# A change to a kernel

A Trainium2 kernel in raw Bass for eight cores. Each change is traced through the code before it is run; then its result is given, and at the end why.

## The inputs

From the reference program:

~~~python
D_MODEL = 1024
BATCH = 8
SEQ = 2048
DEPTH = 4
GRID_W = 64
CTX_LEN = 256
N_MIXERS = 3
Q_BLOCK = 128
ROPE_THETA = 10000.0
LN_EPS = 1e-5
RMS_EPS = 1e-6
NEG_INF = -1e30
A_HEADS = 8
A_KV_HEADS = 2
A_HEAD_DIM = 128
B_HEADS = 16
B_KV_HEADS = 4
B_HEAD_DIM = 64
WINDOW = 128
C_HEADS = 8
C_HEAD_DIM = 64
N_GROUPS = 4
EXPERTS_PER_GROUP = 8
EXPERT_FF = 512
TOP_K = 2
N_A = (DEPTH + 2) // 3
N_B = (DEPTH + 1) // 3
N_C = DEPTH // 3
DEEPNORM_ALPHA = (2.0 * DEPTH) ** 0.25
DEEPNORM_BETA = (8.0 * DEPTH) ** -0.25
kernel_name = 'hybrid_diffusion_backbone'
def setup_inputs(seed: int = 0) -> dict:
    key = jax.random.key(seed)
    ks = iter(jax.random.split(key, 32))
    D = D_MODEL
    def nrm(shape, scale):
        return jax.random.normal(next(ks), shape, jnp.float32) * scale
    a_qkv = (A_HEADS + 2 * A_KV_HEADS) * A_HEAD_DIM
    b_qkv = (B_HEADS + 2 * B_KV_HEADS) * B_HEAD_DIM
    c_qkv = 3 * 2 * C_HEADS * C_HEAD_DIM
    n_exp = N_GROUPS * EXPERTS_PER_GROUP
    return {
        'x': nrm((BATCH, SEQ, D), 1.0),
        'c': nrm((BATCH, D), 1.0),
        'ctx': nrm((BATCH, CTX_LEN, D), 1.0),
        'c_ctx': nrm((D,), 1.0),
        'w_mod': nrm((DEPTH, D, 6 * D), 0.5 * D ** -0.5),
        'b_mod': nrm((DEPTH, 6 * D), 0.02),
        'ln_gain': 1.0 + nrm((DEPTH, 2, D), 0.02),
        'ln_bias': nrm((DEPTH, 2, D), 0.02),
        'a_w_qkv': nrm((N_A, D, a_qkv), D ** -0.5),
        'a_q_gain': 1.0 + nrm((N_A, A_HEAD_DIM), 0.02),
        'a_k_gain': 1.0 + nrm((N_A, A_HEAD_DIM), 0.02),
        'a_w_o': nrm((N_A, A_HEADS * A_HEAD_DIM, D), DEEPNORM_BETA * (A_HEADS * A_HEAD_DIM) ** -0.5),
        'b_w_qkv': nrm((N_B, D, b_qkv), D ** -0.5),
        'b_sink': nrm((N_B, B_HEADS), 0.5),
        'b_w_o': nrm((N_B, B_HEADS * B_HEAD_DIM, D), DEEPNORM_BETA * (B_HEADS * B_HEAD_DIM) ** -0.5),
        'c_w_qkv': nrm((N_C, D, c_qkv), D ** -0.5),
        'c_lam_q1': nrm((N_C, C_HEAD_DIM), 0.1),
        'c_lam_k1': nrm((N_C, C_HEAD_DIM), 0.1),
        'c_lam_q2': nrm((N_C, C_HEAD_DIM), 0.1),
        'c_lam_k2': nrm((N_C, C_HEAD_DIM), 0.1),
        'c_subln_gain': 1.0 + nrm((N_C, 2 * C_HEAD_DIM), 0.02),
        'c_w_o': nrm((N_C, 2 * C_HEADS * C_HEAD_DIM, D), DEEPNORM_BETA * (2 * C_HEADS * C_HEAD_DIM) ** -0.5),
        'moe_w_group': nrm((DEPTH, D, N_GROUPS), D ** -0.5),
        'moe_b_group': nrm((DEPTH, N_GROUPS), 0.01),
        'moe_w_expert': nrm((DEPTH, D, n_exp), D ** -0.5),
        'moe_b_expert': nrm((DEPTH, n_exp), 0.01),
        'moe_w_gate': nrm((DEPTH, N_GROUPS, EXPERTS_PER_GROUP, D, EXPERT_FF), D ** -0.5),
        'moe_w_up': nrm((DEPTH, N_GROUPS, EXPERTS_PER_GROUP, D, EXPERT_FF), D ** -0.5),
        'moe_w_down': nrm((DEPTH, N_GROUPS, EXPERTS_PER_GROUP, EXPERT_FF, D), DEEPNORM_BETA * EXPERT_FF ** -0.5),
    }
~~~

## The kernel

This version passes the check below. Parts that the changes do not touch are left out, as marked.

~~~python
import contextlib
import itertools
import math
import numpy as np
import concourse.bass as bass
import concourse.mybir as mybir
from concourse.bass_utils import run_bass_kernel_spmd
F32 = mybir.dt.float32
BF16 = mybir.dt.bfloat16
I32 = mybir.dt.int32
AF = mybir.ActivationFunctionType
ALU = mybir.AluOpType
AX = mybir.AxisListType
D = 1024
SEQ = 2048
NCTX = 256
NT = SEQ + NCTX
NTILE = NT // 128
DEPTH = 4
ALPHA = (2.0 * DEPTH) ** 0.25
LN_EPS = 1e-5
RMS_EPS = 1e-6
# ... lines 23 to 35 stand in the diff
        self.ring = ring
        self.reg = None
        self.eng = eng
        self.fn = fn
        self.deps = deps
        self.dma = dma
# ... lines 42 to 45 left out
        self.bg = False
class Prog:
    ENGS = ("pe", "act", "dve", "pool", "sp")
# ... lines 49 to 57 left out
    def add(self, eng, fn, r=(), w=(), dma=False, bg=False, ring=None):
# ... lines 59 to 72 left out
        ring = ring or eng
        op = _Op(eng, fn, deps, dma, idx, ring)
        op.bg = bg
# ... lines 76 to 97 left out
    def pe(self, fn, r=(), w=()):
        return self.add("pe", fn, r, w)
    def act(self, fn, r=(), w=()):
        return self.add("act", fn, r, w)
    def dve(self, fn, r=(), w=()):
        return self.add("dve", fn, r, w)
    def pool(self, fn, r=(), w=()):
        return self.add("pool", fn, r, w)
    def dma(self, eng, fn, r=(), w=(), bg=False, ring=None):
        return self.add(eng, fn, r, w, dma=True, bg=bg, ring=ring)
    def emit(self):
# ... lines 109 to 124 left out
        for op in ops:
            if op.dma:
# ... lines 127 to 129 left out
                op.dsem = (op.ring, n % rl)
# ... lines 131 to 139 left out
        with contextlib.ExitStack() as es:
            csem = {e: es.enter_context(nc.semaphore("s_" + e)) for e in self.ENGS}
            dsem = {}
            for e in dcount:
                for k in range(min(ring_len(e), dcount[e])):
                    dsem[(e, k)] = es.enter_context(nc.semaphore("d_%s_%d" % (e, k)))
# ... lines 146 to 212 left out
            def _(eng):
                run("pe", eng)
            @block.scalar
            def _(eng):
                run("act", eng)
            @block.vector
            def _(eng):
                run("dve", eng)
            @block.gpsimd
            def _(eng):
                run("pool", eng)
            @block.sync
            def _(eng):
                run("sp", eng)
def _consts():
# ... lines 228 to 238 left out
    def tab(hd):
        nf = hd // 4
        t = np.arange(SEQ)
        row = (t // 64).astype(np.float32)
# ... lines 243 to 272 left out
INPUT_SHAPES = {
# ... lines 274 to 284 left out
def build_nc(n_layers=DEPTH):
    nc = bass.Bass("TRN2", target_bir_lowering=False)
    I = {k: nc.dram_tensor(k, v, F32, kind="ExternalInput").ap() for k, v in INPUT_SHAPES.items()}
    out = nc.dram_tensor("out", [SEQ, D], F32, kind="ExternalOutput").ap()
    xs = nc.dram_tensor("xs_scr", [NT, D], F32, kind="Internal").ap()
    md = nc.dram_tensor("md_scr", [4, 2, 6 * D], F32, kind="Internal").ap()
    hd_ = nc.dram_tensor("h_scr", [NT, D], BF16, kind="Internal").ap()
    ys = nc.dram_tensor("y_scr", [MAXB * 128, D], F32, kind="Internal").ap()
    wc = [nc.dram_tensor("wc_scr%d" % k, [32, 128, WSLOT], BF16, kind="Internal").ap() for k in range(n_layers)]
    base = [16512]
    def alloc(name, shape, dt, off=None):
        nbytes = int(np.prod(shape[1:])) * (2 if dt == BF16 else 4)
        if off is None:
            off = base[0]
            base[0] += (nbytes + 63) // 64 * 64
        return nc.alloc_sbuf_tensor_at(name, shape, dt, offset=off)
# ... lines 301 to 307 left out
    modT = alloc("modT", [128, 8, 8], F32)
    small = alloc("small", [128, 64], F32)
    esb = alloc("esb", [128, 16], F32)
    lnp = alloc("lnp", [128, 2, D], F32)
    gb = alloc("gb", [128, 2, D], F32)
    wr = alloc("wr", [128, 8, 36], F32)
    brb = alloc("brb", [128, 36], F32)
# ... lines 315 to 319 left out
    btab = alloc("btab", [1, 68, 4], I32)
    rscr = alloc("rscr", [128, 64], F32)
    onesF = alloc("onesF", [1, 128], F32)
    W0 = base[0]
    KB = 1024
# ... lines 325 to 329 left out
    lamv = alloc("lamv", [128, 4, 64], F32, W0 + 66 * KB)
    zt = alloc("zt", [128, D], F32, W0 + 67 * KB)
    wv = alloc("wv", [128, 8, 512], BF16, W0 + 58 * KB)
    hT = alloc("hT", [128, 8, NT], BF16, W0 + 72 * KB)
    qT = alloc("qT", [128, 8, NT], BF16, W0 + 108 * KB)
    wbuf = alloc("wbuf", [128, NSLOT * WSLOT], BF16, W0)
# ... lines 336 to 340 left out
    M0 = W0 + 144 * KB
    wring = [alloc("wring%d" % i, [128, 8, 128], BF16, M0 + 2 * KB * i) for i in range(4)]
    w_o = alloc("w_o", [128, 8, D], BF16, M0)
    hF = [alloc("hF%d" % i, [128, D], F32, W0 + 72 * KB + 4 * KB * i) for i in range(2)]
    hB = [alloc("hB%d" % i, [128, 8, 128], BF16, W0 + 80 * KB + 2 * KB * i) for i in range(2)]
    Lall = alloc("Lall", [128, NTILE, 36], F32, M0 + 28 * KB)
    xg = [alloc("xg%d" % i, [128, D], BF16, M0 + 2 * KB * i) for i in range(4)]
    xT = [alloc("xT%d" % i, [128, 8, 128], BF16, M0 + 8 * KB + 2 * KB * i) for i in range(2)]
    sil = [alloc("sil%d" % i, [128, 512], F32, M0 + 12 * KB + 2 * KB * i) for i in range(2)]
    hid = [alloc("hid%d" % i, [128, 4, 128], BF16, M0 + 16 * KB + KB * i) for i in range(2)]
    hidT = [alloc("hidT%d" % i, [128, 4, 128], BF16, M0 + 18 * KB + KB * i) for i in range(2)]
    yo = [alloc("yo%d" % i, [128, D], F32, M0 + 20 * KB + 4 * KB * i) for i in range(2)]
    rA = [alloc("rA%d" % i, [128, NTILE, 32], F32, M0 + 2304 * i) for i in range(6)]
    rB = [alloc("rB%d" % i, [128, NTILE], F32, M0 + 6 * 2304 + 128 * i) for i in range(16)]
    rC = [alloc("rC%d" % i, [128, 32, NTILE], F32, M0 + 16 * KB + 2304 * i) for i in range(2)]
    rI = [alloc("rI%d" % i, [128, 2, NTILE], I32, M0 + 21 * KB + 256 * i) for i in range(4)]
    rE = [alloc("rE%d" % i, [128, 32], F32, M0 + 22 * KB + 128 * i) for i in range(8)]
    bM = alloc("bM", [128, NTILE, 32], BF16, M0 + 23 * KB)
    rG = alloc("rG", [128, 5, NTILE, 4], F32, M0 + 24 * KB + 512)
    assert NSLOT * WSLOT * 2 <= 120 * KB
    ohr = alloc("ohr", [128, 2 * NTILE, 128], BF16, W0 + 120 * KB)
    ohq = alloc("ohq", [128, 2 * NTILE, MAXB], BF16, W0 + 120 * KB + 9216)
    ohx = alloc("ohx", [128, 2 * NTILE, 2, MAXB], BF16, W0 + 120 * KB + 9216 + 4864)
    S = [alloc("S%d" % i, [128, 512], F32, M0 + 18 * KB + 2 * KB * i) for i in range(4)]
# ... lines 365 to 371 stand in the diff
    m_sb = alloc("m_sb", [2, 6 * D], F32, W0 + 32 * KB)
    bm = alloc("bm", [2, 6 * D], F32, W0 + 56 * KB)
    psall = nc.alloc_psum_tensor("psall", [128, 4096], F32)
    ps = [psall[:, i * 512:(i + 1) * 512] for i in range(8)]
    PS = ["ps%d" % i for i in range(8)]
    P = Prog(nc)
    P.dma("sp", lambda e: e.dma_start(out=identF[:], in_=I["k_ident"]), w=["identF"])
    P.dma("pool", lambda e: e.dma_start(out=rt128[:], in_=I["k_rt128"]), w=["rt128"])
    P.dma("pool", lambda e: e.dma_start(out=rt64[:], in_=I["k_rt64"]), w=["rt64"])
    P.dve(lambda e: e.memset(ones_bf[:], 1.0), w=["ones_bf"])
    P.dve(lambda e: e.memset(onesF[:], 1.0), w=["onesF"])
    P.dma("sp", lambda e: e.dma_start(out=aux[:], in_=I["k_aux"]), w=["aux"])
    P.dma("pool", lambda e: e.dma_start(out=ltri[:], in_=I["k_aux"][:, 128:256]), w=["ltri"])
    P.dma("pool", lambda e: e.dma_start(out=identB[:], in_=I["k_ident"]), w=["identB"])
    P.dma("sp", lambda e: e.dma_start(out=cT[:, :, 0], in_=I["c"].rearrange("(c p) -> p c", p=128)), w=["cT"])
    P.dma("sp", lambda e: e.dma_start(out=cT[:, :, 1], in_=I["c_ctx"].rearrange("(c p) -> p c", p=128)), w=["cT"])
    P.act(lambda e: e.activation(out=sT[:], in_=cT[:], func=AF.Silu), r=["cT"], w=["sT"])
    cnt = 0
    for i in range(n_layers):
        for r_ in range(2):
            P.dma("sp", lambda e, i=i, r_=r_: e.dma_start(out=bm[r_:r_ + 1, :], in_=I["b_mod"][i:i + 1, :]), w=["bm"])
        for j in range(12):
            s = cnt % 2
            cnt += 1
            P.dma("sp", lambda e, i=i, j=j, s=s: e.dma_start(
                out=wm[s][:], in_=I["w_mod"][i][:, j * 512:(j + 1) * 512].rearrange("(c p) n -> p c n", p=128)),
# ... lines 398 to 402 left out
                     r=["sT", "wm%d" % s], w=[PS[j % 2]])
            P.dve(lambda e, j=j, pb=pb: e.tensor_tensor(out=m_sb[0:2, j * 512:(j + 1) * 512], in0=pb[0:2, :],
                                                        in1=bm[0:2, j * 512:(j + 1) * 512], op=ALU.add),
# ... lines 406 to 418 stand in the diff
                out=modT[:, slot, :], in_=md[i][row, v * D:(v + 1) * D].rearrange("(c p) -> p c", p=128)),
                r=["md%d" % i], w=["modT%d" % slot])
        for slot in (1, 3):
            P.dve(lambda e, slot=slot: e.tensor_scalar(out=modT[:, slot, :], in0=modT[:, slot, :], scalar1=1.0,
# ... lines 423 to 432 stand in the diff
        for h in range(2):
            P.dve(lambda e, h=h: e.bn_stats(out=st6[:, h, :], in_=src[:, h * 512:(h + 1) * 512]), r=[nm_src], w=["st6" + z])
        P.dve(lambda e: e.bn_aggr(out=rscr[:, o + 12:o + 14], in_=rscr[:, o:o + 12]), r=["st6" + z], w=["mv" + z])
        P.act(lambda e: e.activation(out=rscr[:, o + 14:o + 15], in_=rscr[:, o + 13:o + 14], func=AF.Ln, bias=small[:, 0:1], scale=1.0),
              r=["mv" + z, "small"], w=["sd" + z])
        P.act(lambda e: e.activation(out=rscr[:, o + 15:o + 16], in_=rscr[:, o + 14:o + 15], func=AF.Exp, scale=-0.5), r=["sd" + z], w=["rstd" + z])
    def ln_apply(t, src, dst, nm_src, nm_dst):
        o, z = 32 * (t % 2), "_%d" % (t % 2)
        P.dve(lambda e: e.tensor_scalar(out=rscr[:, o + 16:o + 17], in0=rscr[:, o + 12:o + 13], scalar1=rscr[:, o + 15:o + 16], scalar2=-1.0,
# ... lines 442 to 449 stand in the diff
            P.pe(lambda e, c=c, pb=pb: e.transpose(out=pb[:, (c % 4) * 128:(c % 4 + 1) * 128],
                                                   in_=src[:, c * 128:(c + 1) * 128], identity=identF[:]),
                 r=[nm_src, "identF"], w=[PS[pb2 + c // 4]])
        for c in range(8):
            pb = ps[pb2 + c // 4]
            pin = pb[:, (c % 4) * 128:(c % 4 + 1) * 128]
            dst = hT[:, c, t * 128:(t + 1) * 128]
            if c % 2 == 0:
# ... lines 458 to 485 stand in the diff
        while cvq and cvq[0][0] <= i:
            conv_one()
    nblk = [0]
    def gather_tile(t):
        k = t % 4
        for q in range(2):
            P.dma("pool", lambda e, q=q: e.indirect_dma_start(
                out=yg[:, k, q, :], out_offset=None, in_=ys,
                in_offset=bass.IndirectOffsetOnAxis(ap=dest[:, q, t:t + 1], axis=0)),
                r=["dest"] + ["ys_%d" % b for b in range(nblk[0])], w=["yg%d_%d" % (k, q)])
    def load_x1(t):
        P.dma("sp", lambda e: e.dma_start(out=cx[t % 5][:], in_=xs[t * 128:(t + 1) * 128, :]), r=["xs_%d" % t], w=["cx%d" % (t % 5)])
    def combine_tile(t):
        k = t % 4
        row = 0 if t < 16 else 1
# ... lines 501 to 507 left out
        y0, y1 = yg[:, k, 0, :], yg[:, k, 1, :]
        n0, n1, xn = "yg%d_0" % k, "yg%d_1" % k, "cx%d" % (t % 5)
        P.dve(lambda e: e.tensor_scalar(out=y0, in0=y0, scalar1=wts[:, 0, t:t + 1], scalar2=None, op0=ALU.mult),
# ... lines 511 to 517 stand in the diff
    P.dve(lambda e: e.memset(small[:, 0:1], LN_EPS), w=["small"])
    P.dve(lambda e: e.memset(small[:, 1:2], RMS_EPS), w=["small"])
    def layer(i):
        kind, jj = i % 3, i // 3
# ... lines 522 to 554 stand in the diff
        for t in range(NTILE + lag):
            if t < NTILE:
                p1a_a(t)
            if 1 <= t < NTILE + 1:
                p1a_n(t - 1)
            if t >= lag:
# ... lines 561 to 582 stand in the diff
                  r=["small"], w=["small"])
            P.dma("sp", lambda e: e.dma_start(out=small[:, 7:8], in_=I["c_subln_gain"][0].rearrange("(p o) -> p o", o=1)), w=["small"])
            P.dve(lambda e: e.tensor_scalar(out=small[:, 7:8], in0=small[:, 7:8], scalar1=1.0 - lam_init, scalar2=None, op0=ALU.mult),
                  r=["small"], w=["small"])
        if i == 0:
            P.pool(lambda e: e.memset(zt[:], 0.0), w=["zt"])
            for b in range(32, MAXB):
                P.dma("sp", lambda e, b=b: e.dma_start(out=ys[b * 128:(b + 1) * 128, :], in_=zt[:]), r=["zt"], w=["ys_%d" % b])
# ... lines 591 to 596 left out
            bidx[0] = (bidx[0] + 1) % 6
            return Bs[bidx[0]], "B%d" % bidx[0]
        wcnt = [0]
        def load_wchunk(cols_list):
# ... lines 601 to 608 stand in the diff
        def proj_fm(wt, wnm, dstT, dst_c, dst_nm, mode):
            for (t0, n) in ST:
                if t0 >= SEQ and False:
                    continue
# ... lines 613 to 619 stand in the diff
                for kc in range(8):
                    P.pe(lambda e, kc=kc, pA=pA, t0=t0, n=n: e.matmul(pA[:, 0:n], lhsT=wt[:, kc, :], rhs=hT[:, kc, t0:t0 + n],
                                                                     start=(kc == 0), stop=(kc == 7)),
                         r=[wnm, wnm + "b"] + hT_names(t0, n), w=[nA])
                dst = dstT[:, dst_c, t0:t0 + n]
                dnm = "%s_%d_%d" % (dst_nm, dst_c, t0)
                if mode in ("A_q", "A_k"):
                    gcol = small[:, 2:3] if mode == "A_q" else small[:, 3:4]
# ... lines 628 to 632 left out
                    P.act(lambda e, qg=qg, pA=pA, n=n, gcol=gcol: e.activation(out=qg[:, 0:n], in_=pA[:, 0:n], func=AF.Identity, scale=gcol),
                          r=[nA, "small"], w=[qgn])
                    rs, rsn = nS()
                    P.act(lambda e, rs=rs, pB=pB, n=n: e.activation(out=rs[:, 0:n], in_=pB[:, 0:n], func=AF.Ln, scale=1.0 / 128,
                                                                   bias=small[:, 1:2]), r=[nB_, "small"], w=[rsn])
# ... lines 638 to 654 left out
                else:
# ... lines 656 to 668 left out
                    else:
                        P.act(lambda e, pA=pA, n=n, dst=dst: e.activation(out=dst, in_=pA[:, 0:n], func=AF.Identity), r=[nA], w=[dnm])
        def names_fm(nm, c, t0, n):
            res = []
            for (a, b) in ST:
                if a < t0 + n and t0 < a + b:
                    res.append("%s_%d_%d" % (nm, c, a))
            return res
        def plan(g):
            if kind == 0:
                ch = [([(0, (4 * g + j) * 128, 128)], qT, 4 * g + j, "qT", "A_q") for j in range(4)]
                ch.append(([(0, 1024 + g * 128, 128)], kT, 0, "kT", "A_k"))
            elif kind == 1:
# ... lines 682 to 684 left out
                ch = [([(0, (4 * g + j) * 128, 128)], qT, 4 * g + j, "qT", "rope") for j in range(4)]
                ch += [([(0, 1024 + (4 * g + j) * 128, 128)], kT, j, "kT", "rope") for j in range(4)]
            return ch
# ... lines 688 to 695 stand in the diff
            todo = [c[0] for c in chunks[3:]]
            if g == 0 and kind == 1:
                P.pool(lambda e: e.memset(Vb[:], 1.0), w=["Vb_%d" % t for t in range(NTILE)])
            load_wv(g)
            for ci, (cols, dstT, dc, dnm, mode) in enumerate(chunks):
                wt, wnm = ahead.pop(0)
                if todo:
                    ahead.append(load_wchunk(todo.pop(0)))
                proj_fm(wt, wnm, dstT, dc, dnm, mode)
            if g == 0:
# ... lines 706 to 716 stand in the diff
                          r=[pvn], w=["Vb_%d" % t])
                else:
# ... lines 719 to 725 stand in the diff
                conv_time(i, us)
                G = len(groups)
                pts = {}
                def qk(gi):
                    ents, c0, c1, ri = groups[gi]
                    b0 = 2 * (gi % 2)
                    bn = [PS[b0], PS[b0 + 1]]
                    for s_, ent in enumerate(ents):
                        lhs, rhs, names = qk_fn(ent)
                        P.pe(lambda e, s_=s_, lhs=lhs, rhs=rhs: e.matmul(ps[b0 + s_][:, c0:c1], lhsT=lhs, rhs=rhs[:, c0:c1], start=True, stop=True),
# ... lines 736 to 740 left out
                    src = psall[:, b0 * 512:(b0 + 2) * 512].rearrange("p (a b) -> p a b", a=2)
                    P.act(lambda e: e.activation(out=pt[:, :, c0:c1], in_=src[:, :, c0:c1], func=AF.Exp, scale=scale), r=bn, w=pn)
# ... lines 743 to 747 left out
                def pv(gi):
                    ents, c0, c1, ri = groups[gi]
# ... lines 750 to 771 left out
            if kind == 0:
                for j in range(4):
                    h = 4 * g + j
                    for (t0, n) in ST:
                        if t0 >= SEQ and not need_ctx:
                            continue
                        kcs = lat_kcs if t0 < SEQ else ctx_kcs
                        a = acnt[0] % 2
                        acnt[0] += 1
                        ob, zb = 4 + a, 6 + a
                        qn = "qT_%d_%d" % (h, t0)
                        def out_fn(h=h, t0=t0, n=n, ob=ob, zb=zb, qn=qn):
# ... lines 784 to 796 left out
            elif kind == 1:
                for qc in range(4 * g, 4 * g + 4):
                    kvl = (qc - 4 * g) // 2
                    for ti, (t0, n) in enumerate(ST):
# ... lines 801 to 812 left out
                        def out_fn(qc=qc, t0=t0, n=n, obs=obs, qn=qn):
# ... lines 814 to 828 left out
            else:
                for j in range(4):
                    h = 4 * g + j
                    for (t0, n) in ST:
                        if t0 >= SEQ and not need_ctx:
                            continue
                        kcs = lat_kcs if t0 < SEQ else ctx_kcs
                        a = acnt[0] % 2
                        acnt[0] += 1
                        zb = 6 + a
                        qn = "qT_%d_%d" % (h, t0)
                        def out_fn(h=h, t0=t0, n=n, zb=zb, qn=qn):
                            S0, S1, S2, S3_ = S
                            P.dve(lambda e: e.tensor_copy(out=S2[:, 0:n], in_=ps[4][:, 0:n]), r=[PS[4]], w=["S2"])
                            P.act(lambda e: e.activation(out=S3_[:, 0:n], in_=ps[5][:, 0:n], func=AF.Identity, scale=small[:, 6:7]),
                                  r=[PS[5], "small"], w=["S3"])
                            P.act(lambda e: e.activation(out=S0[:, 0:n], in_=ps[zb][:, 0:n], func=AF.Ln), r=[PS[zb] + "_0", PS[zb] + "_1"], w=["S0"])
# ... lines 846 to 848 left out
                            for u, (ra, rb) in enumerate(((S0, S1), (S1, S0))):
# ... lines 850 to 854 left out
                                  r=["S2", "S3"], w=[qn])
                        attend([([(kc, 0), (kc, 1)], 0, n, None) for kc in kcs],
                               lambda ent, j=j, h=h, t0=t0, n=n, qn=qn: (
# ... lines 858 to 864 stand in the diff
                    h = 4 * g + j
                    for (t0, n) in ST:
                        if t0 >= SEQ and not need_ctx:
# ... lines 868 to 871 left out
                        onm = "qT_%d_%d" % (h, t0)
# ... lines 873 to 876 left out
                        P.act(lambda e, rs=rs, pb=pb, n=n: e.activation(out=rs[:, 0:n], in_=pb[:, 0:n], func=AF.Ln, scale=1.0 / 128, bias=small[:, 1:2]),
                              r=[pbn, "small"], w=[rsn])
                        P.act(lambda e, rs=rs, n=n: e.activation(out=rs[:, 0:n], in_=rs[:, 0:n], func=AF.Exp, scale=-0.5), r=[rsn], w=[rsn])
                        P.dve(lambda e, rs=rs, h=h, t0=t0, n=n: e.scalar_tensor_tensor(out=qT[:, h, t0:t0 + n], in0=qT[:, h, t0:t0 + n], scalar=small[:, 7:8],
# ... lines 881 to 901 stand in the diff
            for half in range(2):
                py, pyn = ps[half], PS[half]
                for c in range(8):
                    P.pe(lambda e, c=c, py=py, t=t, half=half: e.matmul(py[:], lhsT=qT[:, c, t * 128:(t + 1) * 128],
                                                                         rhs=w_o[:, c, half * 512:(half + 1) * 512],
                                                                         start=(c == 0), stop=(c == 7)),
# ... lines 908 to 914 stand in the diff
                      r=[tbn, "xt%d" % s], w=["xr%d" % (t % 4)])
        def p3_ln(t):
            nm = "xr%d" % (t % 4)
            ln_apply(t, xr[t % 4][:], xr[t % 4][:], nm, nm)
            P.dma("sp", lambda e: e.dma_start(out=xs[t * 128:(t + 1) * 128, :], in_=xr[t % 4][:]), r=[nm], w=["xs_%d" % t])
        def load_hrow(row):
            for q, v in ((0, 4), (1, 3)):
                P.dma("sp", lambda e, q=q, v=v: e.dma_start(
# ... lines 923 to 931 stand in the diff
            if t == 16:
                load_hrow(1)
            P.dve(lambda e: e.scalar_tensor_tensor(out=hF[k][:], in0=hrow[:, 0, :], scalar=1.0, in1=xr[t % 4][:], op0=ALU.add, op1=ALU.mult),
# ... lines 935 to 937 left out
            P.act(lambda e: e.activation(out=hB[k][:], in_=hF[k][:].rearrange("p (k c) -> p c k", c=8), func=AF.Identity),
                  r=["hF%d" % k], w=["hB%d" % k])
            P.dma("sp", lambda e: e.dma_start(out=hd_[t * 128:(t + 1) * 128, :], in_=hB[k][:].rearrange("p c k -> p (c k)")),
                  r=["hB%d" % k], w=["hd_%d" % t])
            pb2 = 2 + 2 * k
            for c in range(8):
                pb = ps[pb2 + c // 4]
                P.pe(lambda e, c=c, pb=pb: e.transpose(out=pb[:, (c % 4) * 128:(c % 4 + 1) * 128],
                                                       in_=hF[k][:, c * 128:(c + 1) * 128], identity=identF[:]),
                     r=["hF%d" % k, "identF"], w=[PS[pb2 + c // 4]])
            P.dve(lambda e: e.tensor_copy(out=hTf[:, 0:4, :], in_=ps[pb2][:].rearrange("p (c n) -> p c n", c=4)),
                  r=[PS[pb2]], w=["hTf_0"])
            P.act(lambda e: e.activation(out=hTf[:, 4:8, :], in_=ps[pb2 + 1][:].rearrange("p (c n) -> p c n", c=4), func=AF.Identity),
                  r=[PS[pb2 + 1]], w=["hTf_1"])
            pr, prn = ps[6 + k], PS[6 + k]
# ... lines 953 to 959 stand in the diff
                ln_stats(t, xr[t % 4][:], "xr%d" % (t % 4))
            if 1 <= t < n_tok_tiles + 1:
                p3_ln(t - 1)
            if t >= 2:
                p3_b(t - 2)
        P.barrier()
        NB = MAXB if need_ctx else 63
# ... lines 967 to 972 stand in the diff
        load_ln(i, 1)
        route(n_tok_tiles, NB)
        moe(NB, i)
        P.barrier()
    btw = [None]
    def route(T, NB):
# ... lines 979 to 985 left out
        def red(out, a, op):
            dv(lambda e: e.tensor_reduce(out=out, in_=a, axis=AX.X, op=op))
        def b3(x, n):
            return x.unsqueeze(2).broadcast_to([128, T, n])
# ... lines 990 to 1026 left out
        for q, (c0, w_) in enumerate(cuts):
# ... lines 1028 to 1043 left out
        tt(Pre, Pre, Rk, ALU.add, r=["Rk"])
# ... lines 1045 to 1098 left out
    def moe(NB, li):
# ... lines 1100 to 1114 left out
        def gath(j):
            k = j % 4
            P.dma("pool", lambda e: e.indirect_dma_start(out=xg[k][:], out_offset=None, in_=hd_,
                                                         in_offset=bass.IndirectOffsetOnAxis(ap=lst[:, j:j + 1], axis=0)),
                  r=["lst"] + ["hd_%d" % t for t in range(comb_tiles[0])], w=["xg%d_%d" % (li, k)], bg=True, ring="gx%d" % li)
        def wload(j):
            def go(e):
                if "r" not in preg:
                    preg["r"] = [e.alloc_register("wl%d_%d" % (z, li)) for z in range(3)]
                e.reg_load(preg["r"], btab[0:1, j, 0:3])
                ve, vf, vs = (e.snap(preg["r"][0], min_val=0, max_val=31), e.snap(preg["r"][1], min_val=0, max_val=1),
                              e.snap(preg["r"][2], min_val=0, max_val=(NSLOT - 1) * WSLOT))
                src = wc[li][bass.ds(ve, 1)].rearrange("o p n -> (o p) n")
                ins = e.dma_start(out=wbuf[:, bass.ds(vs, WSLOT)], in_=src, cond=vf)
                drop(e, vs, 0)
# ... lines 1130 to 1136 stand in the diff
                P.pe(lambda e, c=c: e.transpose(out=ps[6].bitcast(BF16)[:, c * 128:(c + 1) * 128], in_=xg[k][:, c * 128:(c + 1) * 128], identity=identB[:]),
                     r=["xg%d_%d" % (li, k), "identB"], w=[PS[6]])
            src = ps[6].bitcast(BF16)
            P.act(lambda e: e.activation(out=xT[x][:].rearrange("p c n -> p (c n)"), in_=src, func=AF.Identity), r=[PS[6]], w=["xT%d" % x])
        def stB(j):
            x = j % 2
            deps = ["Ws%d" % ex for ex in range(min(j + 1, NSLOT))] + (["Wt%d" % j] if j >= NSLOT else [])
            for q in range(2):
                pb, pn = ps[2 * q + x], PS[2 * q + x]
                for c in range(8):
                    def f(e, q=q, c=c, pb=pb):
                        if q == 0 and c == 0:
                            if "p" not in preg:
                                preg["p"] = [e.alloc_register("ws%d_%d" % (z, li)) for z in range(3)]
# ... lines 1151 to 1189 left out
        for j in range(NB + 1):
# ... lines 1191 to 1198 left out
            if 1 <= j and j - 1 + NSLOT < NB:
                at(j - 1 + NSLOT, wload)
            if j + 4 < NB:
                at(j + 4, gath)
        P.cur = None
    for i_ in range(n_layers):
        layer(i_)
    for t in range(17):
        if t < 16:
# ... lines 1208 to 1214 stand in the diff
        P.emit()
    return nc
_CONSTS = None
def kernel(**inputs):
    global _CONSTS
    if _CONSTS is None:
        _CONSTS = _consts()
    nc = build_nc()
    shared = {}
    for k, shp in INPUT_SHAPES.items():
        if k in ("x", "c", "ctx"):
            continue
        src = _CONSTS[k] if k.startswith("k_") else inputs[k]
        shared[k] = np.ascontiguousarray(np.asarray(src, dtype=np.float32)).reshape(shp)
# ... lines 1229 to 1237 left out
~~~

## The check

Each version is built for the chip and then run in the instruction-level simulator with its race detector on. The run must end, and the outputs must be finite and agree with the reference within bounds. A version can fail by a data race, a semaphore race, a deadlock, NaN or inf, wrong values, a read of memory that it has not written, or a refusal by the build. The simulator fills memory that was never written with NaN and refuses most reads of bytes that still belong to an earlier tile. The race detector takes semaphore waits and drains, with what follows from them, as order. Queue order serves between TensorE's matmuls and transposes, except in the row-tile case below; on another engine it does not order a compute instruction's write after an earlier compute instruction's read, whatever the distance. It also counts as data races, when nothing orders them, two engines on one PSUM bank and 32-partition quadrant, reads included; two matmuls from different row tiles of one tiling mode into one bank and quadrant; and two Pool instructions in which different Q7 cores both read or both write the same 16 partitions, the cores being counted from each operand's start partition. A wait on an engine's compute instruction covers its earlier compute instructions. Most reads of SBUF or PSUM bytes last written under another tensor's name are refused, padding included.

## Change 1, to the kernel above

~~~diff
--- before.py
+++ after.py
@@ -23,13 +23,13 @@
 THETA = 10000.0
 ST = [(0, 512), (512, 512), (1024, 512), (1536, 512), (2048, 256)]
 DMA_RING = 8
-RING_OF = {"conv": 3}
+RING_OF = {"conv": 6}
 def ring_len(name):
     return RING_OF.get(name, DMA_RING)
 MAXB = 67
 WSLOT = 12288
 NSLOT = 5
-CONV_US = 9.0
+CONV_US = 8.5
 class _Op:
     __slots__ = ("eng", "fn", "deps", "dma", "sig", "dsem", "dval", "idx", "bg", "ring", "reg")
     def __init__(self, eng, fn, deps, dma, idx, ring):
@@ -365,7 +365,7 @@
     hTf = alloc("hTf", [128, 8, 128], F32, M0 + 18 * KB + 2 * KB * 3)
     Ball = alloc("Ball", [128, 6, 512], BF16, M0 + 26 * KB)
     Bs = [Ball[:, i, :] for i in range(6)]
-    xt = [alloc("xt%d" % i, [128, D], F32, M0 + 32 * KB + 4 * KB * i) for i in range(2)]
+    xt = [alloc("xt%d" % i, [128, D], F32, o) for i, o in enumerate((M0 + 32 * KB, M0 + 36 * KB, W0 + 48 * KB, W0 + 52 * KB))]
     end = M0 + 40 * KB
     assert end <= 229344, end
     wm = [alloc("wm%d" % i, [128, 8, 512], F32, W0 + 16 * KB * i) for i in range(2)]
@@ -406,13 +406,9 @@
                   r=[PS[j % 2], "bm"], w=["m_sb"])
         P.dma("sp", lambda e, i=i: e.dma_start(out=md[i], in_=m_sb[0:2, :]), r=["m_sb"], w=["md%d" % i])
     P.barrier()
-    def bcast_row(dst_fn, n, src_row, dst_names):
-        P.dma("sp", lambda e: e.dma_start(out=xt[1][0:1, 0:n], in_=src_row.rearrange("(o n) -> o n", o=1)), w=["xt1"])
-        for c0 in range(0, n, 512):
-            w_ = min(512, n - c0)
-            P.pe(lambda e, c0=c0, w_=w_: e.matmul(ps[7][:, 0:w_], lhsT=onesF[0:1, :], rhs=xt[1][0:1, c0:c0 + w_], start=True, stop=True),
-                 r=["xt1", "onesF"], w=[PS[7]])
-            P.act(lambda e, c0=c0, w_=w_: e.activation(out=dst_fn(c0, w_), in_=ps[7][:, 0:w_], func=AF.Identity), r=[PS[7]], w=dst_names)
+    prol = [True]
+    def bcast_row(dst_ap, src_row, name, r=()):
+        P.dma("sp", lambda e: e.dma_start(out=dst_ap, in_=src_row.rearrange("(o n) -> o n", o=1).broadcast_to([128, src_row.shape[0]])), r=r, w=[name])
     def load_mod(i):
         for slot, (v, row) in enumerate([(0, 0), (1, 0), (0, 1), (1, 1)]):
             P.dma("sp", lambda e, slot=slot, v=v, row=row: e.dma_start(
@@ -423,10 +419,10 @@
                                                        scalar2=None, op0=ALU.add), r=["modT%d" % slot], w=["modT%d" % slot])
     def load_gate(i, v):
         for row in range(2):
-            bcast_row(lambda c0, w_, row=row: gb[:, row, c0:c0 + w_], D, md[i][row, v * D:(v + 1) * D], ["gb"])
+            bcast_row(gb[:, row, :], md[i][row, v * D:(v + 1) * D], "gb%d" % row, r=["md%d" % i])
     def load_ln(i, j):
-        bcast_row(lambda c0, w_: lnp[:, 0, c0:c0 + w_], D, I["ln_gain"][i, j, :], ["lnp"])
-        bcast_row(lambda c0, w_: lnp[:, 1, c0:c0 + w_], D, I["ln_bias"][i, j, :], ["lnp"])
+        bcast_row(lnp[:, 0, :], I["ln_gain"][i, j, :], "lnp0")
+        bcast_row(lnp[:, 1, :], I["ln_bias"][i, j, :], "lnp1")
     def ln_stats(t, src, nm_src):
         o, z = 32 * (t % 2), "_%d" % (t % 2)
         st6 = rscr[:, o:o + 12].rearrange("p (a b) -> p a b", a=2)
@@ -442,8 +438,8 @@
                                         op0=ALU.mult, op1=ALU.mult), r=["mv" + z, "rstd" + z], w=["nb" + z])
         P.act(lambda e: e.activation(out=dst, in_=src, func=AF.Identity, scale=rscr[:, o + 15:o + 16], bias=rscr[:, o + 16:o + 17]),
               r=[nm_src, "rstd" + z, "nb" + z], w=[nm_dst])
-        P.pool(lambda e: e.tensor_tensor(out=dst, in0=dst, in1=lnp[:, 0, :], op=ALU.mult), r=[nm_dst, "lnp"], w=[nm_dst])
-        P.pool(lambda e: e.tensor_tensor(out=dst, in0=dst, in1=lnp[:, 1, :], op=ALU.add), r=[nm_dst, "lnp"], w=[nm_dst])
+        P.pool(lambda e: e.tensor_tensor(out=dst, in0=dst, in1=lnp[:, 0, :], op=ALU.mult), r=[nm_dst, "lnp0"], w=[nm_dst])
+        P.pool(lambda e: e.tensor_tensor(out=dst, in0=dst, in1=lnp[:, 1, :], op=ALU.add), r=[nm_dst, "lnp1"], w=[nm_dst])
     def build_hT_tile(src, nm_src, t, sc_slot, sh_slot, pb2):
         for c in range(8):
             pb = ps[pb2 + c // 4]
@@ -458,28 +454,47 @@
                 P.act(lambda e, pin=pin, dst=dst, c=c: e.activation(out=dst, in_=pin, func=AF.Identity,
                                                                     scale=modT[:, sc_slot, c:c + 1],
                                                                     bias=modT[:, sh_slot, c:c + 1]),
-                      r=[PS[pb2 + c // 4], "modT%d" % sc_slot, "modT%d" % sh_slot], w=["hT_%d" % t])
+                      r=[PS[pb2 + c // 4], "modT%d" % sc_slot, "modT%d" % sh_slot], w=["hT_%d_0" % t])
             else:
                 P.dve(lambda e, pin=pin, dst=dst, c=c: e.tensor_scalar(out=dst, in0=pin, scalar1=modT[:, sc_slot, c:c + 1],
                                                                        scalar2=modT[:, sh_slot, c:c + 1], op0=ALU.mult,
                                                                        op1=ALU.add),
-                      r=[PS[pb2 + c // 4], "modT%d" % sc_slot, "modT%d" % sh_slot], w=["hT_%d" % t])
+                      r=[PS[pb2 + c // 4], "modT%d" % sc_slot, "modT%d" % sh_slot], w=["hT_%d_1" % t])
     def hT_names(t0, n):
-        return ["hT_%d" % t for t in range(t0 // 128, (t0 + n) // 128)]
+        return ["hT_%d_%d" % (t, z) for t in range(t0 // 128, (t0 + n) // 128) for z in range(2)]
     def wsrc_of(i):
         return [I["moe_w_gate"][i].rearrange("g e (p c) n -> (g e) p (c n)", c=8),
                 I["moe_w_up"][i].rearrange("g e (p c) n -> (g e) p (c n)", c=8),
                 I["moe_w_down"][i].rearrange("g e (p c) n -> (g e) p (c n)", c=4)]
-    cvq = [(i, e, q) for i in range(n_layers) for e in range(32) for q in range(3)]
+    KCOLS = {0: 1536, 1: 1536, 2: 3072}
+    wq_s = [None] + [nc.dram_tensor("wq_scr%d" % k, [128, 8 * KCOLS[k % 3]], BF16, kind="Internal").ap() for k in range(1, n_layers)]
+    wo_s = [None] + [nc.dram_tensor("wo_scr%d" % k, [128, 8 * D], BF16, kind="Internal").ap() for k in range(1, n_layers)]
+    cvq = []
+    for i_ in range(n_layers):
+        if i_:
+            wi = [I["a_w_qkv"], I["b_w_qkv"], I["c_w_qkv"]][i_ % 3][i_ // 3].rearrange("(c p) n -> p c n", p=128)
+            wo_i = [I["a_w_o"], I["b_w_o"], I["c_w_o"]][i_ % 3][i_ // 3].rearrange("(c p) n -> p c n", p=128)
+            nk = KCOLS[i_ % 3]
+            for c in range(0, 8, 2):
+                cvq.append((i_ - 1, wq_s[i_][:, c * nk:(c + 2) * nk].rearrange("p (c n) -> p c n", c=2), wi[:, c:c + 2, :], "wqs%d" % i_))
+            for c in range(0, 8, 4):
+                cvq.append((i_ - 1, wo_s[i_][:, c * D:(c + 4) * D].rearrange("p (c n) -> p c n", c=4), wo_i[:, c:c + 4, :], "wos%d" % i_))
+        for ex in range(32):
+            for q in range(3):
+                cvq.append((i_, wc[i_][ex][:, q * 4096:(q + 1) * 4096], wsrc_of(i_)[q][ex], "wc_%d_%d" % (i_, ex)))
     cvt = [0.0]
     def conv_one():
-        i, ex, q = cvq.pop(0)
-        src = wsrc_of(i)[q][ex]
-        P.dma("pool", lambda e: e.dma_start(out=wc[i][ex][:, q * 4096:(q + 1) * 4096], in_=src), w=["wc_%d_%d" % (i, ex)], bg=True, ring="conv")
+        _, dst, src, nm = cvq.pop(0)
+        P.dma("pool", lambda e: e.dma_start(out=dst, in_=src, **({"max_dma_last_dim": 4096} if nm[1] == "c" else {})), w=[nm + "_%d" % len(cvq)], bg=True, ring="conv")
+        cvn.setdefault(nm, []).append(nm + "_%d" % len(cvq))
+    cvn = {}
     def conv_time(i, us):
         cvt[0] += us
         while cvt[0] >= CONV_US:
             cvt[0] -= CONV_US
+            conv_some(i, 1)
+    def conv_some(i, k):
+        for _ in range(k):
             if cvq and cvq[0][0] <= i + 1:
                 conv_one()
     def conv_flush(i):
@@ -511,7 +526,7 @@
               r=[n0, "wts"], w=[n0])
         P.dve(lambda e: e.scalar_tensor_tensor(out=y0, in0=y1, scalar=wts[:, 1, t:t + 1], in1=y0, op0=ALU.mult, op1=ALU.add),
               r=[n0, n1, "wts"], w=[n0])
-        P.dve(lambda e: e.tensor_tensor(out=y0, in0=y0, in1=gb[:, row, :], op=ALU.mult), r=[n0, "gb"], w=[n0])
+        P.dve(lambda e: e.tensor_tensor(out=y0, in0=y0, in1=gb[:, row, :], op=ALU.mult), r=[n0, "gb%d" % row], w=[n0])
         P.dve(lambda e: e.scalar_tensor_tensor(out=cx[t % 5][:], in0=cx[t % 5][:], scalar=ALPHA, in1=y0, op0=ALU.mult, op1=ALU.add),
               r=[n0, xn], w=[xn])
     comb_tiles = [0]
@@ -522,33 +537,43 @@
         last = (i == DEPTH - 1)
         need_ctx = not last
         n_tok_tiles = NTILE if need_ctx else 16
-        wqkv = [I["a_w_qkv"], I["b_w_qkv"], I["c_w_qkv"]][kind][jj]
-        wo_d = [I["a_w_o"], I["b_w_o"], I["c_w_o"]][kind][jj]
+        if i == 0:
+            wqkv = I["a_w_qkv"][0].rearrange("(c p) n -> p c n", p=128)
+            wo_d = I["a_w_o"][0].rearrange("(c p) n -> p c n", p=128)
+        else:
+            wqkv = wq_s[i].rearrange("p (c n) -> p c n", c=8)
+            wo_d = wo_s[i].rearrange("p (c n) -> p c n", c=8)
         hd = 128 if kind == 0 else 64
         scale = hd ** -0.5
         rt = rt128 if kind == 0 else rt64
         rtn = "rt128" if kind == 0 else "rt64"
         tabd = I["k_tabA"] if kind == 0 else I["k_tabB"]
-        load_mod(i)
-        if i > 0:
+        if i == 0:
+            load_mod(0)
+        else:
             P.barrier()
-        def p1a_a(t):
-            conv_time(i, 5.0 if i == 0 else 0.0)
-            s = t % 2
+        def x_load(t):
             if i == 0:
                 src_d = I["x"][t * 128:(t + 1) * 128, :] if t < 16 else I["ctx"][(t - 16) * 128:(t - 15) * 128, :]
-                P.dma("sp", lambda e, s=s, src_d=src_d: e.dma_start(out=xt[s][:], in_=src_d), w=["xt%d" % s])
+            else:
+                src_d = xs[t * 128:(t + 1) * 128, :]
+            P.dma("sp", lambda e: e.dma_start(out=xt[t % 4][:], in_=src_d), r=["xs_%d" % t], w=["xt%d" % (t % 4)])
+        def p1a_a(t):
+            if i == 0:
+                for u in ([0, 1, 2] if t == 0 else [t + 2]):
+                    if u < NTILE:
+                        x_load(u)
             else:
                 combine_tile(t)
                 ln_stats(t, cx[t % 5][:], "cx%d" % (t % 5))
         def p1a_n(t):
-            s = t % 2
+            s = t % 4
             if i > 0:
                 ln_apply(t, cx[t % 5][:], xt[s][:], "cx%d" % (t % 5), "xt%d" % s)
                 P.dma("sp", lambda e, s=s, t=t: e.dma_start(out=xs[t * 128:(t + 1) * 128, :], in_=xt[s][:]),
                       r=["xt%d" % s], w=["xs_%d" % t])
         def p1a_b(t):
-            s = t % 2
+            s = t % 4
             lat = t < 16
             build_hT_tile(xt[s][:], "xt%d" % s, t, 1 if lat else 3, 0 if lat else 2, 2 * (t % 2))
         lag = 1 if i == 0 else 2
@@ -561,22 +586,30 @@
                 p1a_b(t - lag)
         P.barrier()
         P.dma("sp", lambda e: e.dma_start(out=cosT[:], in_=tabd[0]), w=["cosT"])
+        load_gate(i, 2)
+        load_ln(i, 0)
+        P.dma("sp", lambda e: e.dma_start(out=wr[:, :, 0:4], in_=I["moe_w_group"][i].rearrange("(c p) n -> p c n", p=128)), w=["wr0"])
+        P.dma("sp", lambda e: e.dma_start(out=wr[:, :, 4:36], in_=I["moe_w_expert"][i].rearrange("(c p) n -> p c n", p=128)), w=["wr1"])
+        bcast_row(brb[:, 0:4], I["moe_b_group"][i, :], "brb0")
+        bcast_row(brb[:, 4:36], I["moe_b_expert"][i, :], "brb1")
+        if i + 1 < n_layers:
+            load_mod(i + 1)
         P.dma("sp", lambda e: e.dma_start(out=sinT[:], in_=tabd[1]), w=["sinT"])
         if kind == 0:
             P.dma("sp", lambda e: e.dma_start(out=small[:, 2:3], in_=I["a_q_gain"][jj].rearrange("(p o) -> p o", o=1)), w=["small"])
             P.dma("sp", lambda e: e.dma_start(out=small[:, 3:4], in_=I["a_k_gain"][jj].rearrange("(p o) -> p o", o=1)), w=["small"])
         elif kind == 1:
-            bcast_row(lambda c0, w_: esb[:, c0:c0 + w_], 16, I["b_sink"][0, :], ["esb"])
+            bcast_row(esb[:], I["b_sink"][0, :], "esb")
             P.act(lambda e: e.activation(out=esb[:], in_=esb[:], func=AF.Exp), r=["esb"], w=["esb"])
             P.dma("pool", lambda e: e.dma_start(out=maskb[:], in_=I["k_mask"]), w=["maskb"])
         else:
             lam_init = 0.8 - 0.6 * math.exp(-0.3 * i)
             for q_, nm in enumerate(["c_lam_q1", "c_lam_k1", "c_lam_q2", "c_lam_k2"]):
-                bcast_row(lambda c0, w_, q_=q_: lamv[:, q_, c0:c0 + w_], 64, I[nm][0, :], ["lamv"])
-            P.dve(lambda e: e.tensor_tensor(out=lamv[:, 0, :], in0=lamv[:, 0, :], in1=lamv[:, 1, :], op=ALU.mult), r=["lamv"], w=["lamv"])
-            P.dve(lambda e: e.tensor_tensor(out=lamv[:, 2, :], in0=lamv[:, 2, :], in1=lamv[:, 3, :], op=ALU.mult), r=["lamv"], w=["lamv"])
-            P.dve(lambda e: e.tensor_reduce(out=small[:, 4:5], in_=lamv[:, 0, :], axis=AX.X, op=ALU.add), r=["lamv"], w=["small"])
-            P.dve(lambda e: e.tensor_reduce(out=small[:, 5:6], in_=lamv[:, 2, :], axis=AX.X, op=ALU.add), r=["lamv"], w=["small"])
+                bcast_row(lamv[:, q_, :], I[nm][0, :], "lamv%d" % q_)
+            P.dve(lambda e: e.tensor_tensor(out=lamv[:, 0, :], in0=lamv[:, 0, :], in1=lamv[:, 1, :], op=ALU.mult), r=["lamv0", "lamv1"], w=["lamv0"])
+            P.dve(lambda e: e.tensor_tensor(out=lamv[:, 2, :], in0=lamv[:, 2, :], in1=lamv[:, 3, :], op=ALU.mult), r=["lamv2", "lamv3"], w=["lamv2"])
+            P.dve(lambda e: e.tensor_reduce(out=small[:, 4:5], in_=lamv[:, 0, :], axis=AX.X, op=ALU.add), r=["lamv0"], w=["small"])
+            P.dve(lambda e: e.tensor_reduce(out=small[:, 5:6], in_=lamv[:, 2, :], axis=AX.X, op=ALU.add), r=["lamv2"], w=["small"])
             P.act(lambda e: e.activation(out=small[:, 4:6], in_=small[:, 4:6], func=AF.Exp), r=["small"], w=["small"])
             P.dve(lambda e: e.tensor_tensor(out=small[:, 6:7], in0=small[:, 5:6], in1=small[:, 4:5], op=ALU.subtract), r=["small"], w=["small"])
             P.dve(lambda e: e.tensor_scalar(out=small[:, 6:7], in0=small[:, 6:7], scalar1=-lam_init, scalar2=None, op0=ALU.add),
@@ -601,8 +634,8 @@
             s = wcnt[0] % 4
             wcnt[0] += 1
             for (d0, s0, n) in cols_list:
-                P.dma("pool", lambda e, s=s, d0=d0, s0=s0, n=n: e.dma_start(
-                    out=wring[s][:, :, d0:d0 + n], in_=wqkv[:, s0:s0 + n].rearrange("(c p) n -> p c n", p=128)),
+                P.dma("sp" if i else "pool", lambda e, s=s, d0=d0, s0=s0, n=n: e.dma_start(
+                    out=wring[s][:, :, d0:d0 + n], in_=wqkv[:, :, s0:s0 + n]), r=cvn.get("wqs%d" % i, []),
                     w=["wring%d%s" % (s, "b" if d0 else "")])
             return wring[s], "wring%d" % s
         pcnt = [0]
@@ -613,7 +646,7 @@
                 is_ctx = t0 >= SEQ
                 a = pcnt[0] % 2
                 pcnt[0] += 1
-                conv_time(i, 4.5 * n / 512)
+                conv_time(i, 3.2 * n / 512)
                 pA, nA = ps[a], PS[a]
                 pB, nB_ = ps[2 + a], PS[2 + a]
                 pC, nC = ps[4 + a], PS[4 + a]
@@ -688,8 +721,8 @@
         vcols, vsrc0, vstep = ((128, 1280, 128), (128, 1280, 128), (512, 2048, 512))[kind]
         def load_wv(g):
             vsrc = vsrc0 + g * vstep
-            P.dma("pool", lambda e: e.dma_start(
-                out=wv[:, :, 0:vcols], in_=wqkv[:, vsrc:vsrc + vcols].rearrange("(c p) n -> p c n", p=128)), w=["wv"])
+            P.dma("sp" if i else "pool", lambda e: e.dma_start(
+                out=wv[:, :, 0:vcols], in_=wqkv[:, :, vsrc:vsrc + vcols]), r=cvn.get("wqs%d" % i, []), w=["wv"])
         ahead = [load_wchunk(c[0]) for c in plan(0)[0:3]]
         for g in range(2):
             chunks = plan(g)
@@ -706,11 +739,11 @@
                 ahead = [load_wchunk(c[0]) for c in plan(1)[0:3]]
             for t in range(NTILE):
                 pv, pvn = ps[6 + t % 2], PS[6 + t % 2]
-                conv_time(i, 1.2)
+                conv_time(i, 0.8)
                 for kc in range(8):
                     P.pe(lambda e, kc=kc, pv=pv, t=t, vcols=vcols: e.matmul(pv[:, 0:vcols], lhsT=hT[:, kc, t * 128:(t + 1) * 128],
                                                                              rhs=wv[:, kc, 0:vcols], start=(kc == 0), stop=(kc == 7)),
-                         r=["wv", "hT_%d" % t], w=[pvn])
+                         r=["wv", "hT_%d_0" % t, "hT_%d_1" % t], w=[pvn])
                 if kind == 1:
                     P.act(lambda e, pv=pv, t=t: e.activation(out=Vb[:, t, 0:256].rearrange("p (h d) -> p h d", h=2)[:, :, 0:64],
                                                              in_=pv[:, 0:128].rearrange("p (h d) -> p h d", h=2), func=AF.Identity),
@@ -719,7 +752,7 @@
                     P.act(lambda e, pv=pv, t=t, vcols=vcols: e.activation(out=Vb[:, t, 0:vcols], in_=pv[:, 0:vcols], func=AF.Identity),
                           r=[pvn], w=["Vb_%d" % t])
             if g == 1:
-                P.dma("pool", lambda e: e.dma_start(out=w_o[:], in_=wo_d.rearrange("(c p) n -> p c n", p=128)),
+                P.dma("sp" if i else "pool", lambda e: e.dma_start(out=w_o[:], in_=wo_d), r=cvn.get("wos%d" % i, []),
                       w=["w_o"] + ["wring%d%s" % (z, y) for z in range(4) for y in ("", "b")])
             acnt = [0]
             def attend(groups, qk_fn, pv_fn, z_on, n, obanks, zbank, out_fn, us):
@@ -858,7 +891,7 @@
                                    kT[64 * ent[1]:64 * ent[1] + 64, j, ent[0] * 128:(ent[0] + 1) * 128], qT[64 * ent[1]:64 * ent[1] + 64, h, t0:t0 + n],
                                    names_fm("kT", j, ent[0] * 128, 128) + [qn]),
                                lambda ent, j=j: (Vb[:, ent[0], j * 128:(j + 1) * 128], ["Vb_%d" % ent[0]], ent[1]),
-                               True, n, [4, 5], zb, out_fn, 1.1 * len(kcs) * n / 512)
+                               True, n, [4, 5], zb, out_fn, 1.5 * len(kcs) * n / 512)
             if kind == 2:
                 kk = 0
                 for j in range(4):
@@ -881,21 +914,14 @@
                                                                                        in1=rs[:, 0:n], op0=ALU.mult, op1=ALU.mult),
                               r=[onm, rsn, "small"], w=[onm])
             P.barrier()
-        load_gate(i, 2)
-        load_ln(i, 0)
-        P.dma("sp", lambda e: e.dma_start(out=wr[:, :, 0:4], in_=I["moe_w_group"][i].rearrange("(c p) n -> p c n", p=128)), w=["wr0"])
-        P.dma("sp", lambda e: e.dma_start(out=wr[:, :, 4:36], in_=I["moe_w_expert"][i].rearrange("(c p) n -> p c n", p=128)), w=["wr1"])
-        bcast_row(lambda c0, w_: brb[:, c0:c0 + w_], 4, I["moe_b_group"][i, :], ["brb"])
-        bcast_row(lambda c0, w_: brb[:, 4 + c0:4 + c0 + w_], 32, I["moe_b_expert"][i, :], ["brb"])
+        for u in range(3):
+            x_load(u)
         def p3_a(t):
-            conv_time(i, 16.0)
+            conv_some(i, 1)
             lat = t < 16
-            s = t % 2
-            if i == 0:
-                src_d = I["x"][t * 128:(t + 1) * 128, :] if lat else I["ctx"][(t - 16) * 128:(t - 15) * 128, :]
-            else:
-                src_d = xs[t * 128:(t + 1) * 128, :]
-            P.dma("sp", lambda e, s=s, src_d=src_d: e.dma_start(out=xt[s][:], in_=src_d), r=["xs_%d" % t], w=["xt%d" % s])
+            s = t % 4
+            if t + 3 < n_tok_tiles:
+                x_load(t + 3)
             qn = []
             for c in range(8):
                 qn += names_fm("qT", c, t * 128, 128)
@@ -908,7 +934,7 @@
                          r=["w_o"] + qn, w=[pyn])
                 tb, tbn = S[half], "S%d" % half
                 P.dve(lambda e, tb=tb, py=py, half=half, lat=lat: e.tensor_tensor(out=tb[:], in0=py[:], in1=gb[:, 0 if lat else 1, half * 512:(half + 1) * 512],
-                                                                                   op=ALU.mult), r=[pyn, "gb"], w=[tbn])
+                                                                                   op=ALU.mult), r=[pyn, "gb%d" % (0 if lat else 1)], w=[tbn])
                 P.dve(lambda e, tb=tb, t=t, half=half, s=s: e.scalar_tensor_tensor(out=xr[t % 4][:, half * 512:(half + 1) * 512],
                                                                                     in0=xt[s][:, half * 512:(half + 1) * 512], scalar=ALPHA,
                                                                                     in1=tb[:], op0=ALU.mult, op1=ALU.add),
@@ -923,9 +949,9 @@
                     out=hrow[:, q, :], in_=md[i][row, v * D:(v + 1) * D].rearrange("(o n) -> o n", o=1).broadcast_to([128, D])),
                     r=["md%d" % i], w=["hrow%d" % q])
         def load_static(ex):
-            P.dma("sp", lambda e: e.dma_start(out=wbuf[:, ex * WSLOT:(ex + 1) * WSLOT], in_=wc[i][ex]), r=["wc_%d_%d" % (i, ex)], w=["Ws%d" % ex], bg=True, ring="wld")
+            P.dma("sp", lambda e: e.dma_start(out=wbuf[:, ex * WSLOT:(ex + 1) * WSLOT], in_=wc[i][ex]), r=cvn["wc_%d_%d" % (i, ex)], w=["Ws%d" % ex], bg=True, ring="wld")
         load_hrow(0)
-        for ex in range(3):
+        for ex in range(2):
             load_static(ex)
         def p3_b(t):
             k = t % 2
@@ -953,7 +979,7 @@
             for c in range(8):
                 P.pe(lambda e, c=c, pr=pr: e.matmul(pr[:, 0:36], lhsT=hTf[:, c, :], rhs=wr[:, c, :], start=(c == 0), stop=(c == 7)),
                      r=["hTf_%d" % (c // 4), "wr0", "wr1"], w=[prn])
-            P.dve(lambda e: e.tensor_tensor(out=Lall[:, t, :], in0=pr[:, 0:36], in1=brb[:], op=ALU.add), r=[prn, "brb"], w=["Lall"])
+            P.dve(lambda e: e.tensor_tensor(out=Lall[:, t, :], in0=pr[:, 0:36], in1=brb[:], op=ALU.add), r=[prn, "brb0", "brb1"], w=["Lall"])
         for t in range(n_tok_tiles + 2):
             if t < n_tok_tiles:
                 p3_a(t)
@@ -967,6 +993,7 @@
         nblk[0] = NB
         comb_tiles[0] = n_tok_tiles
         conv_flush(i)
+        load_static(2)
         load_static(3)
         load_static(4)
         load_gate(i, 5)
@@ -1130,7 +1157,7 @@
                 x = src.offset
                 free_vals(e, [x, x * vf, x * vf + vf, x * vf + vf + -1, (x * vf + vf + -1) * 2, ve, vf, vs])
                 return ins
-            P.dma("sp", go, r=["btab"] + ["wc_%d_%d" % (li, ex) for ex in range(32)], w=["Wt%d" % j, "Bk%d" % (j - NSLOT)], bg=True, ring="wld")
+            P.dma("sp", go, r=["btab"] + [z for ex in range(32) for z in cvn["wc_%d_%d" % (li, ex)]], w=["Wt%d" % j, "Bk%d" % (j - NSLOT)], bg=True, ring="wld")
         def stA(j):
             k, x = j % 4, j % 2
             for c in range(8):
@@ -1208,7 +1235,7 @@
             combine_tile(t)
             ln_stats(t, cx[t % 5][:], "cx%d" % (t % 5))
         if t >= 1:
-            u, s = t - 1, (t - 1) % 2
+            u, s = t - 1, (t - 1) % 4
             ln_apply(u, cx[u % 5][:], xt[s][:], "cx%d" % (u % 5), "xt%d" % s)
             P.dma("sp", lambda e, s=s, u=u: e.dma_start(out=out[u * 128:(u + 1) * 128, :], in_=xt[s][:]), r=["xt%d" % s], w=["out_%d" % u])
     with nc.allow_non_contiguous_dma(reason="small per-partition parameter loads"):
~~~

### Trace

**Step 1. The hunks in order.**
- Constants: `RING_OF = {"conv": 6}` gives the conv ring six semaphores. `CONV_US` becomes 8.5.
- `xt` grows from 2 to 4 buffers of 4 KB; the new ones sit at W0+48 KB and W0+52 KB.
- `bcast_row` becomes one broadcast DMA. The matmul through `ps[7]` and the ACT copy go.
- `gb`, `lnp`, `brb` and `lamv` get names per part.
- `build_hT_tile`: ACT writes are named `hT_t_0`, DVE writes `hT_t_1`.
- `cvq` also converts later layers' qkv and output weights into `wq_s` and `wo_s`; `cvn` records the names.
- `load_mod(i + 1)`, `load_gate(i, 2)`, `load_ln(i, 0)`, `wr` and `brb` loads move after the phase 1 barrier.
- x loads run ahead in both phases.
- `load_wchunk`, `load_wv` and `w_o` use SP for i > 0.
- `load_static(2)` moves behind the phase 3 barrier.

**Step 2. Conv ring.** Semaphores: 5 engine ones, 6 conv, and at most 8 each for sp, pool, wld and four gx rings, so 5+6+56 = 67 of the 256 on the core, of which some are reserved. The emission code that guards reuse is left out, but `n % rl` takes its length from `ring_len`.

**Step 3. Placement of `xt[2]` and `xt[3]`.** They cover W0+48..56 KB. `m_sb` is 24 KB from W0+32 KB, so it ends at 56 KB and overlaps both. The prologue ends in `P.barrier()` before any `x_load`. A wbuf slot is 12288·2 = 24 KB: slot 0 is 0..24, slot 1 is 24..48, slot 2 is 48..72. Phase 3 now loads only `for ex in range(2)`, and `load_static(2)` stands after the barrier following the last reads of `xt`. At the next layer the old slot 2 weights were consumed by `stB` and `stD` before the layer's final barrier. Where `cx`, `yg`, `xr` and the tables lie is left out (325 to 329, 336 to 340), so a phase 1 overlap with `cx` or `yg` cannot be decided here.

**Step 4. `bcast_row`.** For `gb[:, row, :]` the destination is [128, 1024] and the source [1024] becomes [1, 1024], then [128, 1024]. For `esb` the length is 16, for `brb` 4 and 32, for `lamv` 64. Each fits. Repeated source elements are harmless; the skill's DMA page allows a broadcast source and forbids only repeated destinations. The `md` read carries `r=["md%d" % i]`. All printed readers carry new names: `lnp0`/`lnp1`, `gb%d` of the row, both `brb` halves, and `lamv0..3` in pairs.

**Step 5. Moved loads.** Does `load_mod(i + 1)` overwrite `modT` while layer i needs it? Apart from `load_mod`'s own in-place `tensor_scalar`, its only printed reader is `build_hT_tile`, finished at the phase 1 barrier. `gb` and `lnp` were read by the combine of the previous layer's output, also before that barrier. They are next overwritten by `load_gate(i, 5)` and `load_ln(i, 1)` after the phase 3 barrier.

**Step 6. `build_hT_tile`, by hand.** Take t = 0, so `pb2` = 0. PE writes c = 0..3 into `ps[0]` and c = 4..7 into `ps[1]`. Then the evacuations follow:
- c = 0: ACT reads `ps[0]` columns 0..127, `w=["hT_0_0"]`.
- c = 1: DVE reads `ps[0]` columns 128..255, `w=["hT_0_1"]`.
- c = 2: ACT reads `ps[0]` columns 256..383, `w=["hT_0_0"]`.
- c = 3: DVE reads `ps[0]` columns 384..511, `w=["hT_0_1"]`.

What ordered c = 0 against c = 1 before? Both wrote `hT_0`, so the write-after-write chain alternated the two engines. With separate names, c = 1 shares with c = 0 only read names: `ps0` and the `modT` slots. Its printed producers are the transpose and modT writes. Both engines may start as soon as the fourth transpose is done.

The bytes differ but the bank does not, and the operands span all 128 partitions. The skill's PSUM page says that ScalarE-read with VectorE-read on one bank and quadrant raises `PSUM_COLLISION`, disjoint columns included. The check counts reads too.

**Step 7. Can something else order them?** PE's next write to bank 0 at t = 2 waits for both readers, but does not order them against each other. For t = 1 the same happens in banks 2 and 3, and for t = 17 in banks 2 and 3 again. `Prog.add`, lines 59 to 72, is left out; whether it makes two readers of a `ps` name wait for each other is not shown. Other printed code does not reveal such a rule: `p3_b` gives DVE bank `pb2` and ACT bank `pb2 + 1`, and the kind 2 `out_fn` gives DVE `ps[4]` and ACT `ps[5]`. From the declared writes alone, the pair is unordered.

**Step 8. Conversions.** `KCOLS` matches (8+4)·128 = 1536, (16+8)·64 = 1536 and 3·2·8·64 = 3072. Each qkv piece is [128, 2, nk] on both sides; each output piece is [128, 4, 1024]. The pop precedes both uses of `len(cvq)`, so written and recorded names agree. `conv_flush(i)` empties tag i, which includes `wqs` and `wos` of layer i+1 because they carry tag `i_ - 1`. How the builder treats `max_dma_last_dim` is not shown.

**Step 9. Is `cvn["wc_%d_%d"]` complete for experts 0 and 1 before phase 3?** Six pieces are needed. Layer 0 projections give ten chunks of 4·3.2+1.6 = 14.4, so 144, and V gives 36·0.8 = 28.8. 172.8/8.5 gives 20 pieces with attention not counted. Layer 1 shows at least eight such chunks, 115 units, thus 13 pieces, with tag 0 pieces already flushed. Layers 2 and 3 have sixteen and ten chunks. Neither a KeyError nor a partial list arises.

**Step 10. SP weight loads.** For i > 0 source and destination are both BF16, so no cast is asked of SP; for i = 0 the fp32 source stays on Pool, as the skill's DMA page requires for casts. `r=cvn.get("wqs%d" % i, [])` holds four names, `wos` two; these waits matter because conversion DMAs are background ones.

**Step 11. x prefetch.** Layer 0: t = 0 loads 0, 1, 2; t = 1 loads 3 into slot 3; t = 8 loads 10 into slot 2; t = 15 loads 17. Slot reuse at t = 2 (tile 4, slot 0) follows the reads of tile 0, by name. Phase 3 loads 0..2, then t+3 up to the last tile; the `xs` read precedes the later `xs_t` write by name. The prefetch holds.

**Step 12. Weighing.** The removed name chain in `build_hT_tile` leaves ACT and DVE reading one PSUM bank at once, from layer 0's first tile. It precedes any effect of the unseen placement. The remaining doubt is a bank rule inside the hidden `Prog.add`. The forecast is a data race on `ps[0]`.

Verdict before the run: it fails with a data race (chance of passing: 42 in 100).

### Result

The version failed with a data race.

~~~text
PsumBankConflict: PSUM bank conflict (core 0): DVE READ(psall) and the earlier Activation READ(psall) both use PSUM bank 0, partitions 0-31, and nothing orders them: the earlier instruction is Activation instruction #2 and engine DVE is only synchronized with Activation instructions through #1.
Prior Instruction I-71597 : ACT Activation out=[dt.bfloat16@hT_73_set:[[18432, 128], [1, 128]]] in=[dt.float32@psall_set:[[4096, 128], [1, 128]], dt.float32@modT_50_set:[[64, 128], [1, 1]], dt.float32@modT_50_set+8:[[64, 128], [1, 1]], 0] func=ActivationFunctionType.Identity  update:S[s_act]++1
Current Instruction I-93696 : DVE TensorScalarPtr out=[dt.bfloat16@hT_73_set+2304:[[18432, 128], [1, 128]]] in=[dt.float32@psall_set+128:[[4096, 128], [1, 128]], dt.float32@modT_50_set+9:[[64, 128], [1, 1]], dt.float32@modT_50_set+1:[[64, 128], [1, 1]]] op0=AluOpType.mult reverse0=False op1=AluOpType.add reverse1=False apply_transpose=False is_tensor_scalar_addr=False is_scalar_tensor_tensor=False is_tensor_tensor_scan=False negate_second_output=False  update:S[s_dve]++1
~~~

## Trying a fix

Step 6 found this fault: its tile 0 pair. Activation instruction #2, reading `psall` from column 0, is c = 0; the DVE read at `psall+128`, with `modT` +9 and +1, is c = 1. The split should give each engine its own bank.

~~~diff
--- before.py
+++ after.py
@@ -451,5 +451,5 @@
             pin = pb[:, (c % 4) * 128:(c % 4 + 1) * 128]
             dst = hT[:, c, t * 128:(t + 1) * 128]
-            if c % 2 == 0:
+            if c < 4:
                 P.act(lambda e, pin=pin, dst=dst, c=c: e.activation(out=dst, in_=pin, func=AF.Identity,
                                                                     scale=modT[:, sc_slot, c:c + 1],
~~~

ACT now takes c = 0..3 from bank `pb2`, DVE c = 4..7 from `pb2 + 1`, so no bank has two readers. Each `hT` name still has one writing engine, with four writes, and readers wait for both names. No buffer or semaphore is added. The run stopped at tile 0, so later parts are untested: the hidden placement around `xt[2]` and `xt[3]`, the conversions and the prefetch. That keeps the chance moderate. Chance of passing: 77 in 100.

The patched version passed the check.

The pass confirms the two-bank split and that no other fault in the kernel trips the check; it was not run on a chip. The patch cures the fault: within a tile each engine has a bank to itself, no wait between the two is added, and the split `hT` names stay. By the declared names, DVE's first evacuation of a tile now waits for the eighth transpose, the last into bank `pb2 + 1`, and no longer for the fourth. The hidden placement and `max_dma_last_dim` passed along with the rest, not tested alone.

## Why change 1 failed

In the kernel before the change both engines wrote `w=["hT_%d" % t]`, so each evacuation waited for the one before although their `hT` bytes are disjoint. The check counts reads too, per bank and 32-partition quadrant. The Trainium skill's PSUM page measures the same on trn2: such reads, overlapping in time, raise `PSUM_COLLISION`, mostly with wrong data. A chip is therefore exposed too; not run there.

The trace in hindsight. The forecast was right, and for the printed cause: step 6 decided it, and its pair is the one in the message. Step 7 left a doubt about the hidden `Prog.add`; the result settles that it does not order two engines that only read the same `ps` name. Step 3 left the places of `cx` and `yg` open, and step 8 left `max_dma_last_dim` open. The patched version keeps the `xt` places and `max_dma_last_dim` and passes the check, which settles them for the simulator only.

To carry over. When a dependency name shared by two engines' writes is split because the written bytes are disjoint, check whether it was also the only thing keeping those engines' PSUM accesses, reads included, apart in one bank and quadrant.
